# A change to a kernel

A Trainium2 kernel in raw Bass. Each change is traced through the code before it is run; then its result is given, and at the end why.

## The inputs

From the reference program:

~~~python
D_MODEL = 1024
BATCH = 1
SEQ = 256
DEPTH = 1
DEC_BATCH = 8
DEC_SEQ = 1
PAST_LEN = 1024
PAGE_SIZE = 128
HEAD_DIM = 64
NSA_HEADS = 8
NSA_GROUPS = 2
NSA_HPG = NSA_HEADS // NSA_GROUPS
CMP_BLK = 32
CMP_STRIDE = 16
SEL_BLK = 64
N_SEL = 16
WINDOW = 512
MOBA_HEADS = 8
MOBA_BLK = 256
MOBA_TOPK = 3
N_BUCKETS = 32
MAX_DISTANCE = 1024
PEER_HEADS = 8
PEER_N_KEYS = 128
PEER_HALF = 128
PEER_TOPK = 16
N_EXPERTS = PEER_N_KEYS * PEER_N_KEYS
NSA_QB = 64
MOBA_QB = 16
PEER_BLK = 256
DN_ALPHA = (2 * DEPTH) ** 0.25
DN_BETA = (8 * DEPTH) ** -0.25
LN_EPS = 1e-5
NEG = -1e30
SPLIT_SIZES = (NSA_HEADS * HEAD_DIM, 4 * NSA_GROUPS * HEAD_DIM, 2 * NSA_GROUPS * HEAD_DIM,
               3 * NSA_HEADS, MOBA_HEADS * HEAD_DIM, 2 * MOBA_HEADS * HEAD_DIM, 2 * D_MODEL)
N_IN = sum(SPLIT_SIZES)
kernel_name = 'hybrid_nsa_moba_peer_step'
_drawn_inputs = setup_inputs
def setup_inputs(seed: int = 0) -> dict:
    key = jax.random.key(seed)
    ks = jax.random.split(key, 24)
    f32 = jnp.float32
    n_pages = PAST_LEN // PAGE_SIZE
    n_pool = (DEC_BATCH * n_pages * 5) // 4
    win_len = min(WINDOW, PAST_LEN)
    def nrm(k, shape, scale):
        return jax.random.normal(k, shape, f32) * scale
    page_table = jax.random.permutation(ks[5], n_pool)[:DEC_BATCH * n_pages].reshape(DEC_BATCH, n_pages).astype(jnp.int32)
    return {
        'x_prompt': nrm(ks[0], (BATCH, SEQ, D_MODEL), 1.0),
        'x_sample': nrm(ks[1], (DEC_BATCH, DEC_SEQ, D_MODEL), 1.0),
        'cache_nsa': nrm(ks[2], (DEPTH, n_pool, PAGE_SIZE, 4, NSA_GROUPS, HEAD_DIM), 1.0),
        'cache_moba': nrm(ks[3], (DEPTH, n_pool, PAGE_SIZE, 2, MOBA_HEADS, HEAD_DIM), 1.0),
        'state_nsa_win': nrm(ks[4], (DEPTH, DEC_BATCH, win_len, 2, NSA_GROUPS, HEAD_DIM), 1.0),
        'page_table': page_table,
        'w_in': nrm(ks[6], (DEPTH, D_MODEL, N_IN), D_MODEL ** -0.5),
        'nsa_cmp_pe': nrm(ks[7], (DEPTH, 2, CMP_BLK, HEAD_DIM), 0.02),
        'nsa_cmp_w': nrm(ks[8], (DEPTH, 2, CMP_BLK, HEAD_DIM, HEAD_DIM), (CMP_BLK * HEAD_DIM) ** -0.5),
        'w_branch_a': nrm(ks[9], (DEPTH, NSA_HEADS * HEAD_DIM, D_MODEL), (NSA_HEADS * HEAD_DIM) ** -0.5),
        'w_branch_b': nrm(ks[10], (DEPTH, MOBA_HEADS * HEAD_DIM, D_MODEL), (MOBA_HEADS * HEAD_DIM) ** -0.5),
        'w_out': nrm(ks[11], (DEPTH, D_MODEL, D_MODEL), DN_BETA * D_MODEL ** -0.5),
        'ln1_g': 1.0 + nrm(ks[12], (DEPTH, D_MODEL), 0.02),
        'ln1_b': nrm(ks[13], (DEPTH, D_MODEL), 0.02),
        'peer_wq': nrm(ks[14], (DEPTH, D_MODEL, PEER_HEADS * 2 * PEER_HALF), D_MODEL ** -0.5),
        'peer_keys': nrm(ks[15], (DEPTH, PEER_HEADS, 2, PEER_N_KEYS, PEER_HALF), PEER_HALF ** -0.5),
        'peer_u': nrm(ks[16], (DEPTH, N_EXPERTS, D_MODEL), D_MODEL ** -0.5),
        'peer_v': nrm(ks[17], (DEPTH, N_EXPERTS, D_MODEL), DN_BETA),
        'ln2_g': 1.0 + nrm(ks[18], (DEPTH, D_MODEL), 0.02),
        'ln2_b': nrm(ks[19], (DEPTH, D_MODEL), 0.02),
        'rel_bias': nrm(ks[20], (N_BUCKETS, NSA_HEADS + MOBA_HEADS), 0.5),
    }
def setup_inputs(seed=0):
    import zlib
    import numpy as np
    out = dict(_drawn_inputs(seed))
    spreads = {}
    factors = {'nsa_cmp_pe': 3.829, 'ln2_g': 2.91, 'ln2_b': 2.842}
    for name, (base, spread) in spreads.items():
        noise = np.random.default_rng([zlib.crc32(name.encode()), seed]).standard_normal(out[name].shape)
        drawn = base * np.exp(spread * noise) if base else spread * noise
        out[name] = jnp.asarray(drawn.astype(out[name].dtype))
    for name, factor in factors.items():
        out[name] = (out[name] * factor).astype(out[name].dtype)
    return out
~~~

## The kernel

This version passes the check below. Parts that the changes do not touch are left out, as marked.

~~~python
import math
from contextlib import ExitStack
import concourse.bass as bass
from concourse import mybir
F32 = mybir.dt.float32
U32 = mybir.dt.uint32
I32 = mybir.dt.int32
ALU = mybir.AluOpType
ACT = mybir.ActivationFunctionType
AXX = mybir.AxisListType.X
P = 128
D = 1024
KD = D // P
TP = 256
NB = 8
T = TP + NB
HD = 64
NPAIR = 4
PAST = 1024
# ... lines 20 to 22 left out
NCMP_D = PAST // 16 - 1
# ... lines 24 to 27 left out
ROWS = NB * 8
TOPK = 16
NH = 8
T_QA, T_QB, T_KC, T_VC, T_KS, T_VS, T_KW, T_VW, T_KB, T_VB, T_GATE, T_MRG = 0, 4, 8, 9, 10, 11, 12, 13, 14, 18, 22, 23
# ... lines 32 to 34 left out
W_CONV = T_MRG
W_MRG = W_CONV + 2
W_BRANCH = W_MRG + 16
# ... lines 38 to 41 left out
PGRING = 3
PGW = 640
STRIP = 32
# ... lines 45 to 55 left out
C_ID = 0
C_ONE = C_ID + P
C_MASKC = C_ONE + P
C_HM = C_MASKC + 2
C_GSUM = C_HM + 8
C_SELB = C_GSUM + ROWS
# ... lines 62 to 69 left out
C_B24 = C_M24 + 8
C_KRED = C_B24 + 3
C_HMM = C_KRED + 8
C_SELM = C_HMM + 8
NCONST = C_SELM + 8
def ring_slots():
    slots, before, loads, last, count = [], [], [], {}, {}
# ... lines 77 to 87 left out
        last[slot] = n
# ... lines 89 to 98 left out
class Chain:
    def __init__(self, eng, sem):
        self.eng, self.sem, self.base, self.off = eng, sem, 0, 0
# ... lines 102 to 105 left out
    def loose(self, ins):
        self.off += 1
        ins.then_inc(self.sem, 1)
    def settle(self):
        self.eng.wait_ge(self.sem, self.base + self.off)
# ... lines 111 to 116 left out
def hybrid_layer(nc, a):
    ctx = ExitStack()
    with ctx:
        def sb(name, shape, dt=F32):
            return ctx.enter_context(nc.sbuf_tensor(name, shape, dt))
        def sem(name):
            return ctx.enter_context(nc.semaphore(name))
        cst = sb("cst", [P, NCONST])
# ... lines 125 to 131 left out
        ps = ctx.enter_context(nc.psum_tensor("ps", [P, 8, 512], F32))
# ... lines 133 to 136 left out
        small = sb("small", [P, 128])
        ident = cst[:, C_ID:C_ID + P]
        feat = feat_r[:, :].rearrange("p (n t) -> p n t", t=T)
# ... lines 140 to 151 left out
        biasd = big[:, 5376:7426].rearrange("p (m k) -> p m k", m=2)
        win_v = big[:, 8192:12288].rearrange("p (b c d) -> p b c d", b=NB, c=4)
        win_k = big[:, 12288:16384].rearrange("p (b k) -> p b k", b=NB)
        w_out = [big[:, at:at + 4 * D].rearrange("p (n k) -> p n k", n=4) for at in (12288, 8192)]
        pm = big[:, 0:1025]
# ... lines 157 to 159 left out
        pc = big[0:ROWS, 2563:2626]
# ... lines 161 to 163 left out
        pTc = big[0:NCMP_D, 3906:3970]
# ... lines 165 to 168 left out
        kc_dk = sb("kc_dk", [P, NB * NCMP_D])
# ... lines 170 to 172 left out
        vc_dn = x_flat[0:NCMP_D, NKV * P:NKV * P + NB * P].rearrange("p (b c) -> p b c", b=NB)
        o_part = big[:, 7426:7682]
        new_m, own_m, own_n = big[0:NB, 5376:5888], big[0:NB, 5888:6400], big[0:4 * NB, 6400:6528]
        imp, seg, blk = big[0:ROWS, 7682:7745], big[0:ROWS, 7745:7801], big[0:ROWS, 7801:7849]
# ... lines 177 to 181 left out
        vc_dT = xT_r[:, 0:NB * NCMP_D]
        kcx = feat_r[:, T_MRG * T:T_MRG * T + 576].rearrange("p (c g k) -> p c g k", c=2, g=2)
        other = x_flat[:, NKV * P:NKV * P + 2 * NB * NCMP_D].rearrange("p (c b n) -> p c b n", c=2, b=NB)
        other_p = x_flat[:, 2816:2850].rearrange("p (c n) -> p c n", c=2)
        qbd_m = xT_r[:, 0:NB * P].rearrange("p (b j r) -> p b j r", b=NB, j=NPAIR)
        qa_r = sb("qa_r", [P, NB * ROWS])
        qbd_a = qa_r[:, :].rearrange("p (b r) -> p b r", b=NB)
        ez = sb("ez", [P, 2 * ROWS + P])
        gz = sb("gz", [24, ROWS])
# ... lines 191 to 235 left out
        proj_sb, gates_sb = sem("proj_sb"), sem("gates_sb")
# ... lines 237 to 242 left out
        oT_mm, oT_v = sem("oT_mm"), sem("oT_v")
# ... lines 244 to 248 left out
        strips_zero = sem("strips_zero")
        qbd_sb, ez_sb, sd_mm = (sem(n) for n in ("qbd_sb", "ez_sb", "sd_mm"))
        dmax_sb, dexp_sb, imp_rd, imp_mm, pd_sb, pdt_mm, pdt_sb, pnew_mm, pnz_sb = (
            sem(n) for n in ("dmax_sb", "dexp_sb", "imp_rd", "imp_mm", "pd_sb", "pdt_mm", "pdt_sb", "pnew_mm", "pnz_sb"))
# ... lines 253 to 259 left out
        idx_st, idx_go = sem("idx_st"), sem("idx_go")
        uv_in = [sem(f"uv_in{i}") for i in range(SLOTS)]
        dot_sb, v_used, gel_sb = sem("dot_sb"), sem("v_used"), sem("gel_sb")
        ss_out, ss_in = sem("ss_out"), sem("ss_in")
        diag_sb, nm_sb, y_sb, dve_go = sem("diag_sb"), sem("nm_sb"), sem("y_sb"), sem("dve_go")
# ... lines 265 to 272 stand in the diff
        out_w, out_kv, out_y = sem("out_w"), sem("out_kv"), sem("out_y")
        dve_own, pool_own, act_own = sem("dve_own"), sem("pool_own"), sem("act_own")
        block = ctx.enter_context(nc.Block())
        def kind_of(s):
# ... lines 277 to 295 left out
        def _(sp):
            sp.dma_start(xT_r[:, :], a["xT"]).then_inc(xT_in, 16)
            def weight(n):
                if W_BEFORE[n] is not None:
                    sp.wait_ge(w_used, W_BEFORE[n] + 1)
                sp.dma_start(ring[:, W_SLOT[n], :], a["wall"][n]).then_inc(w_in[W_SLOT[n]], 16)
            for n in range(RING):
                weight(n)
            sp.dma_start(cst[:, :], a["consts"]).then_inc(cst_in, 16)
            turns = W_MRG // RING
# ... lines 306 to 310 left out
            for n in range(turns * RING, W_MRG):
                weight(n)
# ... lines 313 to 321 left out
            for half in range(2):
                if half == 0:
                    load_chunk(0, 0, 0, 0, None)
                    sp.dma_start(a["win_sample"][:, 0:511, :], a["win_state"][:, 1:512, :]).then_inc(out_w, 16)
                    sp.wait_ge(w_used, W_MRG)
                    load_chunk(0, 1, 0, 1, None)
                    for n in range(W_MRG, W_MRG + PGRING):
                        weight(n)
                with sp.Fori(1 - half, NB // 2) as i:
                    for r in range(2):
                        load_chunk(0, i * 2 + r, 4 * half, r, i + NB // 2 * half)
            sp.wait_ge(s_sb_, 4 * NPAIR - 1)
# ... lines 334 to 351 stand in the diff
            sp.wait_ge(out_kv, 16 * 9)
            sp.dma_start(x_n[:, 0:2, :], a["x_prompt"].rearrange("(t p) d -> p t d", p=P)).then_inc(x_in, 16)
            sp.dma_start(x_n[0:NB, 2, :], a["x_sample"]).then_inc(x_in, 16)
            sp.dma_start(lnT[:, :, :], a["ln1_T"]).then_inc(lnT_in, 16)
            for c in range(2):
                sp.dma_start(keysT[c], a["keysT"][:, 8 * c:8 * c + 8, :]).then_inc(keys_in, 16)
            for n in range(W_Q, W_Q + 2):
                weight(n)
            for i, nm in enumerate(("ln1_g", "ln1_b", "ln2_g", "ln2_b")):
                sp.dma_start(ln_rows[:, i, :], a[nm].broadcast_to([P, D])).then_inc(ln_in, 16)
            for n in range(W_Q + 2, NW):
                weight(n)
# ... lines 364 to 376 left out
            with nc.allow_non_contiguous_dma(reason="a small re-layout"):
# ... lines 378 to 390 left out
        def _(pool):
# ... lines 392 to 395 left out
            with pool.Fori(0, NB * NPG - 2 * (T_MRG // 2)) as g:
                load_segment(pool, g, ct_in)
            pool.dma_start(bias_p, a["bias_p"].rearrange("p (h k) -> p h k", h=16)).then_inc(bias_in, 16)
            pool.wait_ge(w_used, W_MRG)
            pool.memset(qz[:, :, :, :], 0.0).then_inc(qz_zero, 1)
            pool.dma_start(biasd, a["bias_d"].rearrange("p (m k) -> p m k", m=2)).then_inc(biasd_in, 16)
            pool.dma_start(win_k, a["win_kT"].rearrange("b p k -> p b k")).then_inc(winpg_in, 16)
            pool.dma_start(win_v, a["win_vr"].rearrange("b p c -> p b c")).then_inc(winpg_in, 16)
            pool.wait_ge(qz_zero, 1)
            def stage_q(j, first):
                for m, tile in ((0, T_QA), (1, T_QB)):
                    done = (qza_sb, qzb_sb)[m]
                    if not first:
                        pool.wait_ge(qk_mm, j * 4 + (m - 1))
                    for r in range(2):
                        pool.tensor_copy(qz[r * HD:(r + 1) * HD, m:m + 1, r, :],
                                         feat[r * HD:(r + 1) * HD, bass.ds(j + tile, 1), 0:TP]).then_inc(done, 1)
            pool.wait_ge(proj_sb, T_MRG + 2)
# ... lines 414 to 420 left out
            for r in range(2):
                rows = slice(r * HD, (r + 1) * HD)
                for j in range(NPAIR):
                    st = j * STRIP + r
                    own(pool.tensor_scalar(qm[rows, st:st + (P + 2) * 7 + 1:P + 2], feat[rows, T_QB + j, TP:T], SCALE, None, ALU.mult))
                    st = j + 4 * r
                    own(pool.tensor_scalar(qa_r[rows, st:st + 72 * 7 + 1:72], feat[rows, T_QA + j, TP:T], SCALE, None, ALU.mult))
            own.settle()
            pool.engine_nop().then_inc(qbd_sb, 1)
# ... lines 430 to 460 left out
        def _(act):
            act.sem_inc(proj_sb, 2)
            act.wait_ge(pt_in, 16)
            with act.Fori(0, T_MRG // 2) as i:
                for j in range(2):
                    load_segment(act, i * 2 + (NB * NPG - 2 * (T_MRG // 2) + j), cta_in)
                    act.wait_ge(w_used, i * 2 + (j + 1))
                    nc.scalar.copy(feat[:, bass.ds(i * 2 + j, 1), :], ps[:, j:j + 1, 0:T]).then_inc(proj_sb, 1)
            act.wait_ge(w_used, T_MRG)
            nc.scalar.copy(feat[:, T_GATE, :], ps[:, 0, 0:T]).then_inc(proj_sb, 1)
            act.wait_ge(proj_sb, T_MRG + 2)
            for c in range(2):
                for g in range(2):
                    for r in range(2):
                        nc.scalar.copy(kcx[r * HD:(r + 1) * HD, c, g, 0:TP // 2],
                                       feat[g * HD:(g + 1) * HD, T_KC + c, r:TP:2]).then_inc(kcx_sb, 1)
            nc.scalar.activation(feat[:, T_GATE, :], feat[:, T_GATE, :], ACT.Sigmoid).then_inc(gates_sb, 1)
# ... lines 478 to 494 left out
            for c in range(2):
                act.wait_ge(w_used, W_CONV + c + 1)
                for g in range(2):
# ... lines 498 to 500 left out
                    nc.scalar.copy(other[dst, c, :, :], ps[src, 4 + 2 * c + g, :].rearrange("p (b n) -> p b n", b=NB)[:, :, lo:lo + NCMP_D]
                                   ).then_inc(csh_sb, 1)
            def exps(u, s):
                act.wait_ge(mx_sb, u + 1)
                w = NCMP_P if s == 0 else None
                for t in range(2):
                    for r in range(2):
# ... lines 508 to 513 left out
                        nc.scalar.activation(v, v, ACT.Exp, bias=small[:, 8 * (s % 2) + i:8 * (s % 2) + i + 1],
                                             accum_out=small[:, 8 * (s % 2) + 4 + i:8 * (s % 2) + 5 + i]).then_inc(exp_sb, 1)
# ... lines 516 to 524 left out
                        exps(j * 4 + (s + 1), (s + 1) % 4)
            exps(0, 0)
            with act.Fori(0, NPAIR - 1) as j:
                body(j, False)
            body(NPAIR - 1, True)
# ... lines 530 to 536 stand in the diff
            done = 0
            for i, v in enumerate((pc, pm, psl, pw)):
                for _ in range(EXP_AFTER[i]):
                    merge_copy(done)
                    done += 1
                act.wait_ge(dmax_sb, i + 1)
# ... lines 543 to 555 stand in the diff
                r = P if tt < 2 else NB
                act.wait_ge(var_sb, n + 3)
                nc.scalar.sqrt(stats[0:r, 15:16], stats[0:r, 14:15]).then_inc(std_sb, 1)
            def features(tt):
                act.wait_ge(hT_mm, tt + 1)
# ... lines 561 to 573 left out
            def first_scores(n):
                act.wait_ge(sc0_mm, n + 1)
                at = rest[:, n, :] if n < 2 else scores[:, n * P:(n + 1) * P]
                nc.scalar.copy(at, ps[:, 2 + n % 2, 0:P]).then_inc(sc0_sb, 1)
# ... lines 578 to 600 left out
            def weights(g, q, weight_of, sample=False):
# ... lines 602 to 608 left out
                own.settle()
                for s in range(UNROLL):
                    out, src = (diag[:, q, s, 0:NB], cst[:, C_KRED:C_KRED + NB]) if sample else (diag[:, q, s, :], ident)
# ... lines 612 to 667 left out
        def _(pe):
            mm, tp = nc.tensor.matmul, nc.tensor.transpose
            pe.wait_ge(xT_in, 16)
            def proj_body(it, tiles):
                for j in range(tiles):
                    pe.wait_ge(w_in[j], it * 16 + 16)
                    pe.wait_ge(proj_sb, it * RING + (j + 1))
# ... lines 675 to 681 left out
            pe.wait_ge(proj_sb, T_MRG + 2)
# ... lines 683 to 698 left out
            pe.wait_ge(ct_in, 16 * (NB * NPG - 2 * (T_MRG // 2)))
            pe.wait_ge(cta_in, 16 * 2 * (T_MRG // 2))
            pe.wait_ge(kcx_sb, 8)
            pe.wait_ge(pe_in, 16)
            for c in range(2):
# ... lines 704 to 707 left out
                for i in range(8):
                    w = ring[:, W_SLOT[n], i * P:(i + 1) * P]
                    for g in range(2):
                        mm(ps[:, 4 + 2 * c + g, :].rearrange("p (a n) -> p a n", n=8), w, ct[:, :, c, g, i, :], start=(i == 0), stop=(i == 7))
                    last = mm(ps[:, 1 + c, 0:36].rearrange("p (g n) -> p g n", g=2), w,
# ... lines 713 to 718 left out
            for b in range(NB):
                last = tp(ps[0:NCMP_D, 2 + b // 4, (b % 4) * P:(b % 4 + 1) * P], vc_dT[:, b * NCMP_D:(b + 1) * NCMP_D], ident)
            last.then_inc(vct_mm, 1)
            def keys(s, j):
                if s == 0:
                    return kc_p[:, 0, 0:NCMP_P]
                return feat[:, {1: T_KS, 2: T_KW, 3: T_KB + j}[s], 0:TP]
            def scores(u, j, s):
# ... lines 727 to 734 left out
                for r in range(2):
                    q = qz[:, 1 if s == 3 else 0, r, :]
                    if s == 0:
                        for t in range(2):
                            i = t * 2 + r
                            last = mm(ps[:, bank, i * NCMP_P:(i + 1) * NCMP_P], q[:, t * P:(t + 1) * P], k, start=True, stop=True)
                    else:
                        mm(ps[:, bank, r * TP:(r + 1) * TP], q[:, P:TP], k, start=True, stop=True)
                        last = mm(ps[:, bank + 1, r * P:(r + 1) * P], q[:, 0:P], k[:, 0:P], start=True, stop=True)
# ... lines 744 to 758 left out
            def values(u, j, s):
# ... lines 760 to 764 left out
                for r in range(2):
                    hs = slice(r * HD, (r + 1) * HD)
                    if s == 0:
                        for t in range(2):
                            last = mm(out[:, (t * 2 + r) * HD:(t * 2 + r + 1) * HD], pT[0:NCMP_P, r * 256 + t * P:r * 256 + (t + 1) * P],
# ... lines 770 to 773 left out
                    mm(o1, pT[:, r * 384:r * 384 + P], v(0), start=True, stop=False)
                    mm(o1, pT[:, r * 384 + P:r * 384 + 2 * P], v(1), start=False, stop=True)
                    last = mm(out[:, r * HD:(r + 1) * HD], pT[:, r * 384 + 2 * P:r * 384 + 3 * P], v(0), start=True, stop=True)
                last.then_inc(pv_mm, 1)
            def decode_scores(c):
                half, b = divmod(c, NB)
                if c == 0:
                    pe.wait_ge(qbd_sb, 1)
                if c == NB:
                    pe.wait_ge(kev_sb, 1)
                pe.wait_ge(kv_in[c % 2], 64 * (c // 2 + 1))
                f, l = b == 0, b == NB - 1
                chunk = pages[:, (c % 2) * 4:(c % 2) * 4 + 4, :]
                for j in range(NPAIR):
                    strip = slice(j * STRIP, (j + 1) * STRIP)
                    mm(ps[strip, (5, 7)[half], :], qbd_m[:, b, j, :], chunk[:, :, j * P:(j + 1) * P], start=f, stop=l, tile_position=(0, j * STRIP))
                at = b // 4 * STRIP
                mm(ps[at:at + STRIP, (6, 5)[half], :], qbd_a[:, b, at:at + STRIP], chunk[:, :, 512:640], start=b % 4 == 0, stop=b % 4 == 3,
                   tile_position=(0, at)).then_inc(kv_used[c % 2], 1)
            scores(0, 0, 0)
            pe.wait_ge(vct_sb, 1)
            for u in range(4 * NPAIR):
                if u + 1 < 4 * NPAIR:
                    scores(u + 1, (u + 1) // 4, (u + 1) % 4)
                rows_to_columns(u, u % 4)
# ... lines 799 to 805 stand in the diff
                for i in range(4):
# ... lines 807 to 824 stand in the diff
                if i == 0:
                    pe.wait_ge(xT_in, 32)
                if i >= 2:
                    pe.wait_ge(proj_sb, T_MRG + 2 + (i - 1))
# ... lines 829 to 853 stand in the diff
                mm(ps[0:NB, 3, :], cst[:, C_ZE + 7 - b:C_ZE + 15 - b], sel_m[:, b % 2, :], start=b == 0, stop=b == NB - 1).then_inc(oc_mm, 1)
                if b == 0:
                    for at, t in ((0, T_VS), (2, T_VW)):
                        for g in range(2):
                            mm(ps[0:4 * NB, 2, g * HD:(g + 1) * HD], pnz[:, at + g, :], smp_n[:, t - KV0, g * HD:(g + 1) * HD], start=False, stop=False)
                    mm(ps[0:NB, 3, :], ident[0:NB, 0:NB], new_m, start=False, stop=False)
            for b in range(NB):
# ... lines 861 to 867 stand in the diff
                    for k in range(STRIPS):
                        g = first + k
                        if g % 2 == 0:
                            pe.wait_ge(vp_in[b % 2][g // 2], 32 * (b // 2 + 1))
                        mm(ps[strip[k], moba, :], pTm[:, g, rb], held[:, g, 0:512], start=first == 0, stop=first > 0, tile_position=(0, k * STRIP))
                    for k in range(STRIPS):
                        g = first + k
                        x = mm(ps[strip[k], nsa, 0:P], pTs[:, g, rb], held[:, g, 512:640], start=first == 0, stop=False, tile_position=(0, k * STRIP))
                        if g % 2 == 1:
                            x.then_inc(vp_used[g // 2], 1)
                for k in range(STRIPS):
                    mm(ps[strip[k], nsa, 0:P], pTw[:, k, rb], win_v[:, b, k, :], start=False, stop=k > 0, tile_position=(0, k * STRIP))
                on = ps[strip[0], nsa, 0:P]
# ... lines 881 to 887 stand in the diff
            def branch(n, cols, done):
                w = W_BRANCH + n
                for m in range(2):
                    for k in range(4):
                        last = mm(ps[:, 4 + 2 * (n % 2) + m, cols], ring[:, W_SLOT[w], (m * 4 + k) * P:(m * 4 + k + 1) * P], oT[:, m * 4 + k, cols],
                                  start=(k == 0), stop=(k == 3))
                last.then_inc(done, 1)
            first, others = slice(0, P), slice(P, T)
            for n in range(8):
                w = W_BRANCH + n
# ... lines 898 to 907 left out
            for c in range(2):
                pe.wait_ge(wo_in[c], 16)
                for k in range(KD):
                    last = mm(ps[:, c, :], mT[:, k, first], w_out[c][:, :, k * P:(k + 1) * P], start=(k == 0), stop=(k == KD - 1))
# ... lines 912 to 920 left out
            def features_times(n, cols, done):
                w = W_Q + n
                for k in range(KD):
                    last = mm(ps[:, n % 2, cols], ring[:, W_SLOT[w], k * P:(k + 1) * P], xT[:, k, cols], start=(k == 0), stop=(k == KD - 1))
                last.then_inc(done, 1)
# ... lines 926 to 933 left out
            def first_keys(n):
# ... lines 935 to 937 left out
                mm(ps[:, 2 + n % 2, first], qT2[:, n % 2, first], keys_of(n), start=True, stop=True).then_inc(sc0_mm, 1)
# ... lines 939 to 967 left out
            for n in range(8):
                if n >= 2:
                    pe.wait_ge(mixt_sb, n - 1)
                for k in range(KD):
                    last = mm(ps[:, n % 2, others], w_out[n // 4][:, n % 4, k * P:(k + 1) * P], mT[:, k, others], start=(k == 0), stop=(k == KD - 1))
# ... lines 973 to 1040 left out
        def _(dve):
            own = Chain(dve, dve_own)
            v = nc.vector
            TT, TS, STT = v.tensor_tensor, v.tensor_scalar, v.scalar_tensor_tensor
# ... lines 1045 to 1058 left out
            for r in range(2):
# ... lines 1060 to 1065 left out
                for i, t in ((1, T_KS), (2, T_KW)):
                    own.loose(STT(put(i)[:, 4 * r:4 * r + 4, :], q(T_QA), SCALE,
                        feat[rows, t:t + 1, TP:T].broadcast_to([HD, 4, NB]), ALU.mult, ALU.mult))
            own.loose(TT(gz[:, :].rearrange("p (b h) -> p b h", h=8), feat[0:24, T_GATE, TP:T].unsqueeze(2).broadcast_to([24, NB, 8]),
                   cst[0:24, C_M24:C_M24 + 8].unsqueeze(1).broadcast_to([24, NB, 8]), ALU.mult))
            own.settle()
            v.engine_nop().then_inc(ez_sb, 1)
            for c in range(2):
                dve.wait_ge(csh_sb, 4 * (c + 1))
                half = [slice(g * HD, (g + 1) * HD) for g in range(2)]
                for g in range(2):
                    own.loose(TT(kc_p[half[g], c, :], ps[half[g], 1 + c, 19 * g:19 * g + 17], other_p[half[g], c, :], ALU.add))
                own.settle()
                for g in range(2):
                    dst = (kc_dk[:, :], vc_dT)[c].rearrange("p (b n) -> p b n", b=NB)
                    STT(dst[half[g]], ps[half[g], 4 + 2 * c + g, :].rearrange("p (b n) -> p b n", b=NB)[:, :, g:g + NCMP_D],
                        kc_p[half[g], c, 16:17], other[half[g], c, :, :], ALU.add, ALU.add).then_inc(comp_sb, 1)
                own(TS(kc_p[:, c, 0:NCMP_P], kc_p[:, c, 0:NCMP_P], kc_p[:, c, 16:17], None, ALU.add))
                v.engine_nop().then_inc(comp_sb, 1)
            dve.wait_ge(vct_mm, 1)
            own.loose(v.tensor_copy(vc_pn[:, :], ps[0:NCMP_P, 1, 0:P]))
            for i in range(2):
                own.loose(v.tensor_copy(vc_dn[:, 4 * i:4 * i + 4, :].rearrange("p b c -> p (b c)"), ps[0:NCMP_D, 2 + i, :]))
            own.settle()
            v.engine_nop().then_inc(vct_sb, 1)
            dve.wait_ge(bias_in, 16)
            def add_bias(u, j, s):
# ... lines 1093 to 1096 left out
                buf, mx = s_p[:, b, :], small[:, 8 * b:8 * b + 4]
                if s == 0:
                    for t in range(2):
                        own.loose(STT(buf[:, t * 30:(t + 1) * 30].rearrange("p (r n) -> p r n", r=2),
                            ps[:, bank, t * 30:(t + 1) * 30].rearrange("p (r n) -> p r n", r=2), SCALE,
                            bc_keep[:, :].rearrange("p (t n h) -> p t h n", t=2, h=8)[:, t, bass.ds(j * 2, 2), :], ALU.mult, ALU.add))
                    own.settle()
                    v.tensor_reduce(mx, buf[:, 0:60].rearrange("p (i n) -> p i n", i=4), AXX, ALU.max, negate=True).then_inc(mx_sb, 1)
                    v.engine_nop().then_inc(s_sb_, 1)
                else:
                    h0 = j * 2 + (8 if s == 3 else 0)
                    bias = bias_p[:, bass.ds(h0, 2), :]
                    own.loose(STT(buf[:, 0:512].rearrange("p (r k) -> p r k", r=2), ps[:, bank, :].rearrange("p (r k) -> p r k", r=2), SCALE,
                        bias, ALU.mult, ALU.add))
                    own.loose(STT(buf[:, 512:768].rearrange("p (r k) -> p r k", r=2), ps[:, bank + 1, 0:256].rearrange("p (r k) -> p r k", r=2), SCALE,
                        bias_p[:, bass.ds(h0, 2), P:TP], ALU.mult, ALU.add))
                    own.settle()
                    own(v.tensor_reduce(mx[:, 2:4], buf[:, 0:512].rearrange("p (i n) -> p i n", i=2), AXX, ALU.max, negate=True))
                    v.tensor_reduce(mx[:, 0:2], buf[:, 512:768].rearrange("p (i n) -> p i n", i=2), AXX, ALU.max, negate=True).then_inc(mx_sb, 1)
                    v.engine_nop().then_inc(s_sb_, 1)
            def weigh(u, j, s):
# ... lines 1118 to 1125 left out
                sums, wt = small[:, 8 * b + 4:8 * b + 8], small[:, 16:20]
                if s == 0:
                    own(v.reciprocal(wt, sums))
                    own(TT(wt.rearrange("p (t r) -> p t r", t=2), wt.rearrange("p (t r) -> p t r", t=2),
                           cst[:, C_MASKC:C_MASKC + 2].unsqueeze(2).broadcast_to([P, 2, 2]), ALU.mult))
                else:
                    own(v.reciprocal(wt, sums))
                if s < 3:
                    own(TT(wt.rearrange("p (t r) -> p t r", t=2), wt.rearrange("p (t r) -> p t r", t=2),
# ... lines 1135 to 1139 left out
                if s in (0, 3):
                    TT(out, src, wb, ALU.mult).then_inc(o_sb, 1)
                else:
                    own(TT(o_part[:, :].rearrange("p (t r d) -> p t r d", t=2, r=2), src, wb, ALU.mult))
                    TT(out, out, o_part[:, :].rearrange("p (t r d) -> p t r d", t=2, r=2), ALU.add).then_inc(o_sb, 1)
            def key_half(half):
                dve.wait_ge(kv_used[1], 4 * (half + 1))
                lo = slice(half * 512, (half + 1) * 512)
                mo, se = ps[:, (5, 7)[half], :], ps[0:ROWS, (6, 5)[half], :]
                dve.wait_ge(biasd_in, 16)
                own.loose(v.tensor_reduce(small[:, 48 + 2 * half:50 + 2 * half], mo.rearrange("p (n k) -> p n k", k=256), AXX, ALU.add))
                own.loose(TT(half0[:, 0, :] if half == 0 else pm[:, lo], mo, biasd[:, 1, lo], ALU.add))
                own.loose(TT(half0[0:ROWS, 1, :] if half == 0 else psl[:, lo], se, biasd[0:ROWS, 0, lo], ALU.add))
                if half == 1:
                    own.loose(v.tensor_copy(pm[:, 0:512], half0[:, 0, :]))
                    own.loose(v.tensor_copy(psl[:, 0:512], half0[0:ROWS, 1, :]))
                own.settle()
                v.engine_nop().then_inc(kev_sb, 1)
            add_bias(0, 0, 0)
            for u in range(4 * NPAIR):
# ... lines 1160 to 1162 left out
                if u == NB:
                    key_half(0)
            dve.wait_ge(oT_mm, 1)
            dve.wait_ge(qbd_sb, 1)
            for g in range(4):
                tt, c0 = divmod(g * 4, 8)
# ... lines 1169 to 1189 stand in the diff
            own.loose(TT(pm[:, 1024:1025], small[:, 20:21], biasd[:, 1, 1024:1025], ALU.add))
# ... lines 1191 to 1200 stand in the diff
            own(v.tensor_reduce(blk[:, 0:14], seg[:, :].rearrange("p (n k) -> p n k", k=4), AXX, ALU.add))
            own(v.memset(blk[:, 16:32], 0.0))
            drop_one(R, blk[:, 0:14], 14, blk[:, 17:31], blk[:, 32:46])
            own.loose(TT(psl[:, 0:1024].rearrange("p (n k) -> p n k", k=64), psl[:, 0:1024].rearrange("p (n k) -> p n k", k=64),
                   blk[:, 16:32].unsqueeze(2).broadcast_to([R, 16, 64]), ALU.add))
# ... lines 1206 to 1221 stand in the diff
            own.loose(TS(small[:, 64:72], cst[:, C_HMM:C_HMM + 8], pm[:, 1024:1025], None, ALU.mult))
            for i, p_new in enumerate((psl[:, 1024:1025], pw[:, 512:513])):
# ... lines 1224 to 1229 stand in the diff
                of = ps[:, 7 * half, :].rearrange("p (g j b r) -> p g j b r", g=4, j=NPAIR, r=2)
                for j in range(NPAIR):
                    own.loose(v.tensor_copy(to[:, :, :, j, :], of[:, :, j, 0:NB, :]))
            own.loose(v.tensor_copy(pTs, ps[:, 2, :].rearrange("p (g r) -> p g r", r=ROWS)))
            own.loose(v.tensor_copy(pTw, ps[:, 6, 0:256].rearrange("p (g r) -> p g r", r=ROWS)))
            own.loose(v.tensor_copy(pTc, ps[0:NCMP_D, 6, 256:320]))
# ... lines 1236 to 1242 stand in the diff
            TT(pnz[:, :, :].rearrange("p i (b j) -> p i b j", j=4), sm[0:NB, 104:120].rearrange("p (i j) -> p i j", j=4).unsqueeze(2).broadcast_to([NB, 4, NB, 4]),
               cst[0:NB, C_DIAG:C_DIAG + 8].unsqueeze(1).unsqueeze(3).broadcast_to([NB, 4, NB, 4]), ALU.mult).then_inc(pnz_sb, 1)
            def own_columns(b):
                dve.wait_ge(od_mm, b + 1)
                if b >= 2:
# ... lines 1248 to 1255 stand in the diff
            own.loose(v.tensor_copy(own_n, ps[0:4 * NB, 2, 0:P]))
# ... lines 1257 to 1263 stand in the diff
            def gate_sum(n, cols, done):
                bank = 4 + 2 * (n % 2)
                own.loose(TT(mT[:, n, cols], ps[:, bank, cols], feat[:, T_MRG + n, cols], ALU.mult))
                own.loose(TT(mtmp[:, cols], ps[:, bank + 1, cols], feat[:, T_MRG + 8 + n, cols], ALU.mult))
                own.settle()
                own(TT(mT[:, n, cols], mT[:, n, cols], mtmp[:, cols], ALU.add))
                dve.sem_inc(done, 1)
# ... lines 1271 to 1276 left out
            own.settle()
            v.engine_nop().then_inc(oTd_sb, 1)
            def gate_sum_others(lo, hi):
                for n in range(lo, hi):
                    dve.wait_ge(w_used, W_BRANCH + n + 1)
# ... lines 1282 to 1284 left out
            for c in range(2):
                half = slice(c * 512, (c + 1) * 512)
                dve.wait_ge(out0_mm, c + 1)
                own(STT(x_n[:, 0, half], x_n[:, 0, half], ALPHA, ps[:, c, :], ALU.mult, ALU.add))
                own.loose(v.bn_stats(stats1[:, 0, 6 * c:6 * c + 6], x_n[:, 0, half]))
            own.settle()
            own(v.bn_aggr(mean_var[:, 0, :], stats1[:, 0, :].rearrange("p (a b) -> p a b", a=2)))
            TS(dev1[:, 1, 0:1], mean_var[:, 0, 1:2], EPS, None, ALU.add).then_inc(var_sb, 1)
            gate_sum_others(0, 1)
            dve.wait_ge(std_sb, 1)
            own(v.reciprocal(dev1[:, 1, 0:1], dev1[:, 0, 0:1]))
            TS(x_n[:, 0, :], x_n[:, 0, :], mean_var[:, 0, 0:1], dev1[:, 1, 0:1], ALU.subtract, ALU.mult).then_inc(nrm_sb, 1)
            gate_sum_others(1, 8)
            def mix_others(lo, hi):
                for n in range(lo, hi):
                    dve.wait_ge(mixt_mm, n + 1)
                    cols = slice(n * P, (n + 1) * P)
                    own.loose(STT(x_n[:, 1, cols], x_n[:, 1, cols], ALPHA, ps[:, 2 + n % 2, P:2 * P], ALU.mult, ALU.add))
                    own.loose(STT(x_n[0:NB, 2, cols], x_n[0:NB, 2, cols], ALPHA, ps[0:NB, 2 + n % 2, 2 * P:3 * P], ALU.mult, ALU.add))
                    own.settle()
                    dve.sem_inc(mix_sb, 1)
            def other_stats():
# ... lines 1307 to 1310 left out
                own.settle()
# ... lines 1312 to 1314 left out
                own.settle()
                TS(dev1[:, 1, 1:3], mean_var[:, 1:3, 1], EPS, None, ALU.add).then_inc(var_sb, 1)
            def norm_others():
                dve.wait_ge(std_sb, 2)
                own(v.reciprocal(dev1[:, 1, 1:3], dev1[:, 0, 1:3]))
                for tt in (1, 2):
                    r = P if tt < 2 else NB
                    TS(x_n[0:r, tt, :], x_n[0:r, tt, :], mean_var[0:r, tt, 0:1], dev1[0:r, 1, tt:tt + 1], ALU.subtract, ALU.mult).then_inc(nrm_sb, 1)
            def layer_rows(tt):
                r = P if tt < 2 else NB
                own(TT(x_n[0:r, tt, :], x_n[0:r, tt, :], ln_rows[0:r, 0, :], ALU.mult))
                own(TT(x_n[0:r, tt, :], x_n[0:r, tt, :], ln_rows[0:r, 1, :], ALU.add))
                dve.sem_inc(h_sb, 1)
            norms = [2]
            def layer_norm(tt, g, done, src=None):
# ... lines 1330 to 1334 left out
                own.settle()
                own(v.bn_aggr(stats[0:r, 12:14], stats[0:r, 0:12].rearrange("p (a b) -> p a b", a=2)))
                TS(stats[0:r, 14:15], stats[0:r, 13:14], EPS, None, ALU.add).then_inc(var_sb, 1)
                dve.wait_ge(std_sb, norms[0] + 1)
                norms[0] += 1
                own(v.reciprocal(stats[0:r, 14:15], stats[0:r, 15:16]))
                own(TS(xr, src, stats[0:r, 12:13], stats[0:r, 14:15], ALU.subtract, ALU.mult))
                own(TT(xr, xr, ln_rows[0:r, g, :], ALU.mult))
                TT(xr, xr, ln_rows[0:r, g + 1, :], ALU.add).then_inc(done, 1)
            def find(tt, h, part):
                r, c = (P, 0) if tt < 2 else (ROWS_S, 1)
                halves = range(2)
                gv = best[0:r, c, :]
                carry = lambda: dve.sem_inc(dve_go, 1)
                def largest(k):
                    carry()
                    for i in halves:
                        own.loose(v.max(val[0:r, i, k:k + 8], rest[0:r, i, :]))
                    own.settle()
                    carry()
                    for i in halves:
                        own.loose(v.max_index(idu[0:r, i, k:k + 8], val[0:r, i, k:k + 8], rest[0:r, i, :]))
                    own.settle()
# ... lines 1358 to 1406 left out
            def dot(g, q, turn, hrow):
                if not (isinstance(g, int) and g < GROUPS):
                    dve.wait_ge(gel_sb, g + (1 - GROUPS))
                for s in range(UNROLL):
                    slot = (q % TURN_G) * UNROLL + s
                    dve.wait_ge(uv_in[slot], turn * 16 + 16)
                    v.tensor_tensor_reduce(out=uv_rows[:, slot, 0:D], in0=uv_rows[:, slot, 0:D], in1=hrow, scale=1.0, scalar=0.0,
                                           op0=ALU.mult, op1=ALU.add, accum_out=dots[:, q, s:s + 1]).then_inc(dot_sb, 1)
# ... lines 1415 to 1455 left out
            at = own.base + own.off
# ... lines 1457 to 1466 left out
            at = own.base + own.off
# ... lines 1468 to 1591 left out
~~~

## The check

Each version is built for the chip and then run in the instruction-level simulator with its race detector on. The run must end, and the outputs must be finite and agree with the reference within bounds. A version can fail by a data race, a semaphore race, a deadlock, NaN or inf, wrong values, a read of memory that it has not written, or a refusal by the build. The simulator fills memory that was never written with NaN and refuses most reads of bytes that still belong to an earlier tile.

## Change 1, to the kernel above

~~~diff
--- before.py
+++ after.py
@@ -265,8 +265,11 @@
         nrm_sb, csh_sb = sem("nrm_sb"), sem("csh_sb")
         var_sb, std_sb = sem("var_sb"), sem("std_sb")
         mgate_sb, mixt_mm, mixt_sb, kev_sb = (sem(n) for n in ("mgate_sb", "mixt_mm", "mixt_sb", "kev_sb"))
-        MRG_BANK = [(3, 4)[i % 2] if i < 8 else i % 2 for i in range(16)]
-        EXP_AFTER = (1, 2, 2, 2)
+        MRG_AHEAD = 4
+        MRG_BANK = [(3, 4, 3)[i] if i < 3 else i % 2 for i in range(16)]
+        EXP_AFTER = (0, 0, 1, 1)
+        MRG_BEHIND = [(4,), (5, 6), (7,), (8, 9), (10,), (11, 12), (13,), (14, 15)]
+        win_mm = sem("win_mm")
         brt_mm, m0_sb, out0_mm = (sem(n) for n in ("brt_mm", "m0_sb", "out0_mm"))
         q0_mm, q0_sb, sc0_mm, sc0_sb = (sem(n) for n in ("q0_mm", "q0_sb", "sc0_mm", "sc0_sb"))
         wo_in, lnT_in = [sem("wo_in0"), sem("wo_in1")], sem("lnT_in")
@@ -334,18 +337,19 @@
             sp.dma_start(xT2_flat, a["xT"]).then_inc(xT_in, 16)
             load_values(sp, (0, 2), 0)
             load_values(sp, (0, 2), 1)
-            for n in range(W_MRG + PGRING, W_MRG + 8 + PGRING):
+            for n in range(W_MRG + PGRING, W_MRG + MRG_AHEAD + PGRING):
                 weight(n)
             for b in range(2, NB):
                 load_values(sp, (0, 2), b)
-                if W_MRG + 8 + PGRING + b - 2 < W_BRANCH:
-                    weight(W_MRG + 8 + PGRING + b - 2)
+                for i in MRG_BEHIND[b - 2]:
+                    if W_MRG + i + PGRING < W_BRANCH:
+                        weight(W_MRG + i + PGRING)
             def load_out(c):
                 sp.dma_start(w_out[c], a["wall"][W_OUT + 4 * c:W_OUT + 4 * c + 4].rearrange("n p k -> p n k")).then_inc(wo_in[c], 16)
             sp.wait_ge(od_mm, NB - 1)
             for n in range(W_BRANCH, W_OUT):
                 weight(n)
-            sp.wait_ge(sd_mm, 1)
+            sp.wait_ge(win_mm, 1)
             load_out(0)
             sp.wait_ge(od_mm, NB)
             load_out(1)
@@ -530,7 +534,7 @@
             def merge_copy(i):
                 n = W_MRG + i
                 act.wait_ge(w_used, n + 1)
-                if i < 8:
+                if i < MRG_AHEAD:
                     nc.scalar.copy(feat[:, T_MRG + i, :], ps[:, MRG_BANK[i], 0:T]).then_inc(proj_sb, 1)
                 else:
                     nc.scalar.activation(feat[:, T_MRG + i, :], ps[:, MRG_BANK[i], 0:T], ACT.Sigmoid).then_inc(proj_sb, 1)
@@ -543,13 +547,11 @@
                 rows = P if i == 1 else ROWS
                 nc.scalar.activation(v, v, ACT.Exp, bias=small[0:rows, 32 + i:33 + i],
                                      accum_out=small[0:rows, 36 + i:37 + i]).then_inc(dexp_sb, 1)
-            for i in range(done, 8):
+            for i in range(done, MRG_AHEAD):
                 merge_copy(i)
-            for i in range(2):
-                act.wait_ge(proj_sb, T_MRG + 2 + 8)
-                nc.scalar.activation(feat[:, T_MRG + 4 * i:T_MRG + 4 * i + 4, :], feat[:, T_MRG + 4 * i:T_MRG + 4 * i + 4, :], ACT.Sigmoid
-                                     ).then_inc(mgate_sb, 1)
-            for i in range(8, 16):
+            act.wait_ge(proj_sb, T_MRG + 2 + MRG_AHEAD)
+            nc.scalar.activation(feat[:, T_MRG:T_MRG + MRG_AHEAD, :], feat[:, T_MRG:T_MRG + MRG_AHEAD, :], ACT.Sigmoid).then_inc(mgate_sb, 1)
+            for i in range(MRG_AHEAD, 16):
                 merge_copy(i)
             def deviation(n):
                 tt = n
@@ -799,7 +801,6 @@
                 if u:
                     decode_scores(u - 1)
                 values(u, u // 4, u % 4)
-            decode_scores(15)
             pe.wait_ge(o_sb, 4 * NPAIR)
             for g in range(4):
                 tt, c0 = divmod(g * 4, 8)
@@ -807,18 +808,20 @@
                     last = tp(ps[:, g, i * P:(i + 1) * P],
                               o_n[:, tt, 2 * (c0 + i):2 * (c0 + i) + 2, :].rearrange("p h d -> p (h d)"), ident)
             last.then_inc(oT_mm, 1)
-            pe.wait_ge(oT_v, 1)
+            decode_scores(15)
+            halves = [(b, b // 4 * STRIP) for b in (0, 4, 1, 5, 2, 6, 3, 7)]
+            for b, at in halves:
+                mm(ps[at:at + STRIP, 4, 0:NCMP_D], qbd_a[:, b, at:at + STRIP], kc_dk[:, b * NCMP_D:(b + 1) * NCMP_D], start=b % 4 == 0, stop=b % 4 == 3,
+                   tile_position=(0, at))
+            pe.wait_ge(ez_sb, 1)
+            mm(ps[:, 4, 64:65], ez[:, 2 * ROWS:], cst[:, C_ONE:C_ONE + 1], start=True, stop=True)
+            for i in (1, 2):
+                mm(ps[0:ROWS, 4, 64 + i:65 + i], ez[:, (i - 1) * ROWS:i * ROWS], cst[:, C_ONE:C_ONE + 1], start=True, stop=True)
+            mm(ps[0:ROWS, 4, 72:75], gz[:, :], cst[0:24, C_B24:C_B24 + 3], start=True, stop=True).then_inc(sd_mm, 1)
             pe.wait_ge(winpg_in, 32)
-            for b in range(NB):
-                mm(ps[0:ROWS, 6, :], qbd_a[:, b, :], win_k[:, b, :], start=(b == 0), stop=(b == NB - 1))
-            pe.wait_ge(oT_v, 1)
-            for b in range(NB):
-                last = mm(ps[0:ROWS, 0, 0:NCMP_D], qbd_a[:, b, :], kc_dk[:, b * NCMP_D:(b + 1) * NCMP_D], start=(b == 0), stop=(b == NB - 1))
-            pe.wait_ge(ez_sb, 1)
-            mm(ps[:, 1, 0:1], ez[:, 2 * ROWS:], cst[:, C_ONE:C_ONE + 1], start=True, stop=True)
-            for i in (1, 2):
-                mm(ps[0:ROWS, 1, i:i + 1], ez[:, (i - 1) * ROWS:i * ROWS], cst[:, C_ONE:C_ONE + 1], start=True, stop=True)
-            mm(ps[0:ROWS, 1, 8:11], gz[:, :], cst[0:24, C_B24:C_B24 + 3], start=True, stop=True).then_inc(sd_mm, 1)
+            for b, at in halves:
+                last = mm(ps[at:at + STRIP, 6, :], qbd_a[:, b, at:at + STRIP], win_k[:, b, :], start=b % 4 == 0, stop=b % 4 == 3, tile_position=(0, at))
+            last.then_inc(win_mm, 1)
             def merge_gate(i):
                 n = W_MRG + i
                 pe.wait_ge(w_in[W_SLOT[n]], 16 * W_LOADS[n])
@@ -829,25 +832,26 @@
                 for k in range(KD):
                     last = mm(ps[:, MRG_BANK[i], 0:T], ring[:, W_SLOT[n], k * P:(k + 1) * P], xT2[:, k, :], start=(k == 0), stop=(k == KD - 1))
                 last.then_inc(w_used, 1)
-            for i in range(4):
-                merge_gate(i)
+            pe.wait_ge(oT_v, 1)
             pe.wait_ge(imp_rd, 1)
             mm(ps[0:ROWS, 2, 0:NCMP_D], cst[0:ROWS, C_GSUM:C_GSUM + ROWS], pc, start=True, stop=True).then_inc(imp_mm, 1)
-            for i in range(4, 8):
-                merge_gate(i)
+            merge_gate(0)
+            pe.wait_ge(dmax_sb, 1)
+            merge_gate(1)
+            merge_gate(2)
             pe.wait_ge(pd_sb, 1)
             for g in range(NPG):
                 tp(ps[:, 7 * (g // 4), (g % 4) * P:(g % 4 + 1) * P], pm[:, g * P:(g + 1) * P], ident)
                 tp(ps[:, 2, g * ROWS:(g + 1) * ROWS], psl[:, g * P:(g + 1) * P], cst[0:ROWS, 0:ROWS])
             for g in range(4):
                 tp(ps[:, 6, g * ROWS:(g + 1) * ROWS], pw[:, g * P:(g + 1) * P], cst[0:ROWS, 0:ROWS])
+            mm(ps[0:NB, 6, 320:328], cst[:, C_SELM:C_SELM + 8], small[:, 64:72], start=True, stop=True)
+            mm(ps[0:NB, 6, 328:344], cst[0:ROWS, C_SELB:C_SELB + 8], small[0:ROWS, 72:88], start=True, stop=True).then_inc(pnew_mm, 1)
             tp(ps[0:NCMP_D, 6, 256:320], pc, cst[0:ROWS, 0:ROWS]).then_inc(pdt_mm, 1)
-            mm(ps[0:NB, 1, 16:24], cst[:, C_SELM:C_SELM + 8], small[:, 64:72], start=True, stop=True)
-            mm(ps[0:NB, 1, 24:40], cst[0:ROWS, C_SELB:C_SELB + 8], small[0:ROWS, 72:88], start=True, stop=True).then_inc(pnew_mm, 1)
-            pe.wait_ge(proj_sb, T_MRG + 2 + 8)
+            merge_gate(3)
+            pe.wait_ge(proj_sb, T_MRG + 2 + 3)
             pe.wait_ge(pdt_sb, 1)
             pe.wait_ge(pnz_sb, 1)
-            pe.wait_ge(strips_zero, 1)
             def add_own(b):
                 pe.wait_ge(od_sb, b + 1)
                 mm(ps[0:4 * NB, 2, 0:P], cst[:, C_ZJ + 28 - 4 * b:C_ZJ + 60 - 4 * b], sel_n[:, b % 2, :], start=b == 0, stop=b == NB - 1)
@@ -861,7 +865,9 @@
                 rb = slice(b * 8, (b + 1) * 8)
                 moba, nsa = 4 + 2 * (b % 2), 5 + 2 * (b % 2)
                 strip = [slice(k * STRIP, k * STRIP + 8) for k in range(STRIPS)]
-                if b >= 2:
+                if b < 2:
+                    pe.wait_ge(strips_zero, b + 1)
+                else:
                     pe.wait_ge(od_sb, b - 1)
                 held = vpages[b % 2]
                 for first in range(0, NPG, STRIPS):
@@ -881,7 +887,8 @@
                 mm(on, pTc[:, rb], vc_dn[:, b, :], start=False, stop=True).then_inc(od_mm, 1)
                 if b:
                     add_own(b - 1)
-                merge_gate(8 + b)
+                for i in MRG_BEHIND[b]:
+                    merge_gate(i)
             add_own(NB - 1)
             pe.wait_ge(od_sb, NB)
             pe.wait_ge(proj_sb, T_MRG + 2 + 16)
@@ -1169,21 +1176,26 @@
                 own.loose(v.tensor_copy(oT[:, c0:c0 + 4, tt * P:(tt + 1) * P], ps[:, g, :].rearrange("p (k t) -> p k t", k=4)))
             own.settle()
             v.engine_nop().then_inc(oT_v, 1)
-            key_half(1)
             R = ROWS
             sm = small[0:R, :]
             dve.wait_ge(sd_mm, 1)
-            own.loose(v.tensor_copy(small[:, 20:21], ps[:, 1, 0:1]))
-            own.loose(v.tensor_copy(sm[:, 21:23], ps[0:R, 1, 1:3]))
-            own(v.tensor_copy(sm[:, 28:31], ps[0:R, 1, 8:11]))
+            own.loose(TT(pc, ps[0:R, 4, 0:NCMP_D], biasd[0:R, 0, 31:1024:16], ALU.add))
+            own.loose(v.tensor_copy(small[:, 20:21], ps[:, 4, 64:65]))
+            own.loose(v.tensor_copy(sm[:, 21:23], ps[0:R, 4, 65:67]))
+            own.loose(v.tensor_copy(sm[:, 28:31], ps[0:R, 4, 72:75]))
+            own.settle()
+            v.tensor_reduce(sm[:, 32:33], pc, AXX, ALU.max, negate=True).then_inc(dmax_sb, 1)
+            key_half(1)
             def drop_one(rows, score, n, mask, tmp):
                 own(v.tensor_reduce(small[0:rows, 44:45], score, AXX, ALU.min))
                 own(TS(tmp, score, small[0:rows, 44:45], None, ALU.is_equal))
                 own(TT(tmp, tmp, cst[0:rows, C_IDX + 1:C_IDX + 1 + n], ALU.mult))
                 own(v.tensor_reduce(small[0:rows, 45:46], tmp, AXX, ALU.max))
                 own(TS(mask, cst[0:rows, C_IDX + 1:C_IDX + 1 + n], small[0:rows, 45:46], NEG, ALU.is_equal, ALU.mult))
-            own(TT(pc, ps[0:R, 0, 0:NCMP_D], biasd[0:R, 0, 31:1024:16], ALU.add))
-            v.tensor_reduce(sm[:, 32:33], pc, AXX, ALU.max, negate=True).then_inc(dmax_sb, 1)
+            dve.wait_ge(dexp_sb, 1)
+            own(v.reciprocal(sm[:, 40:41], sm[:, 36:37]))
+            own(TS(pc, pc, sm[:, 40:41], None, ALU.mult))
+            v.engine_nop().then_inc(imp_rd, 1)
             drop_one(P, small[:, 48:52], 4, small[:, 52:56], small[:, 56:60])
             own.loose(TT(pm[:, 0:1024].rearrange("p (n k) -> p n k", k=256), pm[:, 0:1024].rearrange("p (n k) -> p n k", k=256),
                    small[:, 52:56].unsqueeze(2).broadcast_to([P, 4, 256]), ALU.add))
@@ -1191,10 +1203,6 @@
             own.settle()
             dve.wait_ge(dmax_sb, 1)
             v.tensor_reduce(small[:, 33:34], pm, AXX, ALU.max, negate=True).then_inc(dmax_sb, 1)
-            dve.wait_ge(dexp_sb, 1)
-            own(v.reciprocal(sm[:, 40:41], sm[:, 36:37]))
-            own(TS(pc, pc, sm[:, 40:41], None, ALU.mult))
-            v.engine_nop().then_inc(imp_rd, 1)
             dve.wait_ge(imp_mm, 1)
             own(v.tensor_copy(imp[:, :], ps[0:R, 2, 0:NCMP_D]))
             own(TT(seg[:, :], imp[:, 4:60], imp[:, 3:59], ALU.add))
@@ -1206,16 +1214,18 @@
             own.loose(TT(psl[:, 1024:1025], sm[:, 21:22], biasd[0:R, 0, 1024:1025], ALU.add))
             own.settle()
             v.tensor_reduce(sm[:, 34:35], psl, AXX, ALU.max, negate=True).then_inc(dmax_sb, 1)
+            dve.wait_ge(win_mm, 1)
             own.loose(TT(pw[:, 0:512], ps[0:R, 6, :], biasd[0:R, 0, 512:1024], ALU.add))
             own.loose(TT(pw[:, 512:513], sm[:, 22:23], biasd[0:R, 0, 1024:1025], ALU.add))
             own.settle()
             v.tensor_reduce(sm[:, 35:36], pw, AXX, ALU.max, negate=True).then_inc(dmax_sb, 1)
+            dve.wait_ge(dexp_sb, 2)
+            own.loose(TS(pc, pc, sm[:, 28:29], None, ALU.mult))
+            own(v.reciprocal(small[:, 41:42], small[:, 37:38]))
+            own.loose(TS(pm, pm, small[:, 41:42], None, ALU.mult))
             dve.wait_ge(dexp_sb, 4)
-            own.loose(v.reciprocal(small[:, 41:42], small[:, 37:38]))
             own(v.reciprocal(sm[:, 42:44], sm[:, 38:40]))
             own(TT(sm[:, 42:44], sm[:, 42:44], sm[:, 29:31], ALU.mult))
-            own.loose(TS(pc, pc, sm[:, 28:29], None, ALU.mult))
-            own.loose(TS(pm, pm, small[:, 41:42], None, ALU.mult))
             own.loose(TS(psl, psl, sm[:, 42:43], None, ALU.mult))
             own.loose(TS(pw, pw, sm[:, 43:44], None, ALU.mult))
             own.settle()
@@ -1224,6 +1234,8 @@
                 own.loose(TS(sm[:, 72 + 8 * i:80 + 8 * i], cst[0:R, C_HM:C_HM + 8], p_new, None, ALU.mult))
             own.settle()
             v.engine_nop().then_inc(pd_sb, 1)
+            dve.wait_ge(proj_sb, T_MRG + 2 + 2)
+            v.memset(ps[:, 4:6, :], 0.0).then_inc(strips_zero, 1)
             dve.wait_ge(pdt_mm, 1)
             for half in range(2):
                 to = pTm[:, 4 * half:4 * half + 4, :].rearrange("p g (b j r) -> p g b j r", b=NB, j=NPAIR)
@@ -1236,7 +1248,7 @@
             own.settle()
             v.engine_nop().then_inc(pdt_sb, 1)
             dve.wait_ge(pnew_mm, 1)
-            own(v.tensor_copy(sm[0:NB, 96:120], ps[0:NB, 1, 16:40]))
+            own(v.tensor_copy(sm[0:NB, 96:120], ps[0:NB, 6, 320:344]))
             own.loose(TT(new_m.rearrange("p (m d) -> p m d", m=8), smp_n[:, T_VB - KV0:T_VB - KV0 + 4, :].rearrange("p n (r d) -> p (n r) d", r=2),
                sm[0:NB, 96:104].unsqueeze(2).broadcast_to([NB, 8, HD]), ALU.mult))
             own.settle()
@@ -1248,8 +1260,7 @@
                     dve.wait_ge(oc_mm, b - 1)
                 own(TT(sel_n[:, b % 2, :], ps[:, 5 + 2 * (b % 2), 0:P], cst[:, C_MN:C_MN + P], ALU.mult))
                 TT(sel_m[:, b % 2, :], ps[:, 4 + 2 * (b % 2), :], cst[:, C_MM:C_MM + 512], ALU.mult).then_inc(od_sb, 1)
-            dve.wait_ge(proj_sb, T_MRG + 2 + 8)
-            v.memset(ps[:, 4:8, :], 0.0).then_inc(strips_zero, 1)
+            v.memset(ps[:, 6:8, :], 0.0).then_inc(strips_zero, 1)
             for b in range(NB):
                 own_columns(b)
             dve.wait_ge(oc_mm, NB)
@@ -1257,7 +1268,7 @@
             own.loose(v.tensor_copy(own_m, ps[0:NB, 3, :]))
             own.settle()
             v.engine_nop().then_inc(or_sb, 1)
-            dve.wait_ge(mgate_sb, 2)
+            dve.wait_ge(mgate_sb, 1)
             dve.wait_ge(proj_sb, T_MRG + 2 + 16)
             dve.wait_ge(out_kv, 16 * 9)
             first, others = slice(0, P), slice(P, T)
~~~

### Trace

1. Hunks in order.
 - Constants: MRG_AHEAD=4, MRG_BANK becomes 3,4,3 then i%2, EXP_AFTER=(0,0,1,1), MRG_BEHIND, new semaphore `win_mm`.
 - SP: four merge weights ahead, the others through MRG_BEHIND; `load_out(0)` waits on `win_mm`.
 - ACT: four plain copies, one joint sigmoid, twelve direct sigmoids.
 - PE, first part: `decode_scores(15)` after the oT transposes; compressed scores and self scores in bank 4; window scores in bank 6 by column strips; `sd_mm` is split.
 - PE, second part: importance product, then gates 0 to 2, transposes, new-key products in bank 6, gate 3.
 - PE value loop: waits `strips_zero` b+1, gates from MRG_BEHIND.
 - DVE: `pc` before `key_half(1)`, earlier `imp_rd`, split normalisation, memsets of banks 4:6 and 6:8, `mgate_sb` wait 1.

2. Could the first write of bank 4 hit a pending reader? PE passed `pe.wait_ge(o_sb, 4 * NPAIR)` = 16 first, so every value product has been weighed by DVE. That depends on its probabilities having been copied and its scores evacuated. The oT transposes fill banks 0 to 3 and DVE reads those while PE is in 4, 5, 6 and 7. Bank 6 held the half-0 selection scores, read before `kev_sb`, which PE waits for at c == NB. Closed.

3. Are the strips equivalent? The `qa_r` columns are `j + 4*r + 72*b` = 64b + 8b + head, so batch b fills rows 8b to 8b+7. Batches 0..3 lie in rows 0..31 and 4..7 in 32..63. Order is 0,4,1,5,2,6,3,7; start is set at b=0 and b=4, stop at 3 and 7. Two accumulation groups are open in one bank but in different quadrants. The Trainium skill's PSUM page says clearing is per bank and written quadrant, so they are independent. It also lets different column tiles use one bank together. Row tile is 0 for both. Closed.

4. The self-score product `ps[:, 4, 64:65]` has start=True and clears all four quadrants' bits. The strips are finished, bits are cleared but not data, and each later product is a single start/stop. Columns are 0..62, 64, 65, 66 and 72..74: disjoint, and DVE reads exactly these. `ez_sb` covers both `ez` and `gz`. Closed.

5. DVE reads bank 4 after `sd_mm`. `pc` reads `biasd`; `key_half(0)` already waited `biasd_in`. Could `key_half(1)` now overwrite `pc`? It writes `pm` at big 0:1025, `psl`, and small 50:52. `pc` starts at 2563. With `psl` and `pw` 1025 and 513 wide, 1025+1025+513 = 2563 fits just before it. The definition of `half0` is left out. It is only read in this call, but `pc` would now precede that read. `half0` was filled at u == 8 while biases of 16*256 = 4096 columns were still used through u = 15; the bias placement is also left out. No printed line shows an overlap.

6. ACT and DVE exchange. DVE raises `dmax_sb` to 1; ACT has zero copies due and exponentiates `pc`, `dexp_sb`=1. DVE normalises and gives `imp_rd`. PE, past `oT_v`, runs the importance product in bank 2 and then gate 0 in bank 3. DVE raises `dmax_sb` to 2 before waiting for `imp_mm`. ACT does `pm`, `dexp_sb`=2, then copy 0, which needs gate 0. DVE gives 3; ACT does `psl`, then copy 1 needing gate 1, which needs only `dmax_sb` 1. DVE needs `win_mm` for 4, signalled before any gate. ACT does `pw`, `dexp_sb`=4. No cycle.

7. Is gate 1 safe in bank 4? The four DVE reads are settled before the reduction that raises `dmax_sb`, and PE waits for it. Gate 2 returns to bank 3 and waits `proj_sb` T_MRG+2+1, copy 0. Gate 3 is in bank 1, whose transposes DVE drained before `oT_v`. Gate 4 goes to bank 0 after `pdt_sb`. Gate 5 waits four copies, hence copy 3 in bank 1; gate 6 waits five, hence copy 4 in bank 0. Gate 15 waits fourteen, hence copy 13 in bank 1. Closed.

8. Bank 3 then becomes the own-column sum. PE waits `T_MRG + 2 + 3`, so copies 0, 1 and 2 have finished. Bank 2 is drained by the copy into `pTs` before `pdt_sb`. Closed.

9. Early multiplication of `pc` by the gate: might PE still read `pc` for importance? DVE waited `imp_mm` before building `imp`, ahead of it. `pm` is scaled after `dexp_sb` 2, with its reciprocal in an `own` call. Everything settles before `pd_sb`. Closed.

10. New-key products use bank 6 columns 320:344. Transposes fill 0:256 and 256:320. 344 is within 512. The start bits do not erase earlier transposed data, and nothing accumulates. The products precede the transpose carrying `pdt_mm`; matmuls finish in program order, so DVE does not read bank 6 while PE writes it. The operands, small 64:72 and 72:88, are under `pd_sb`. The read `ps[0:NB, 6, 320:344]` follows `pnew_mm`. Closed.

11. Memset 4:6 waits `T_MRG + 2 + 2`, so copy 1 has read bank 4; bank 5 was read in `key_half(1)`. PE is meanwhile in 0, 2, 6, 7, 3 or 1. Memset 6:8 follows the settled copies from 6 and 7 and the `own` read of the new-key values. PE batch 0 uses banks 4 and 5 at `strips_zero` 1; batch 1 uses 6 and 7 at 2. Both increments come from DVE with settled work between. Batches 2 and up wait `od_sb` b-1. Closed.

12. Weights. Initial gates 0..2; SP then loads 3..6. Gates 0 to 3 precede the loop. Batch 0 uses 4, batch 1 uses 5 and 6, batch 2 uses 7, loaded after gate 4 if reuse is three behind. SP at b=2 loads 7; b=3 loads 8,9; b=4 loads 10; b=5 loads 11,12; b=6 loads 13; b=7 loads 14,15, behind gates 11,12 of batch 5. Batch 7 needs 14,15. MRG_BEHIND holds 4..15 once each, total 12. SP reaches b=7 through value slots freed by batch 5, so no cycle. The slot table and `load_values` bodies are left out.

13. Sigmoid coverage: tiles 0..3 are copied raw, then one call after four copies; 4..15 get it directly. One `mgate_sb` increment meets the wait of 1. The joint call also follows gate 3, which needs no later ACT work. Closed.

14. `load_out(0)` writes big 12288:16384, exactly `win_k`. `win_mm` is on the last window product, so the wait moved with the read. `load_out(1)` writes `win_v` after all `od_mm`. Could a hidden waiter use `oT_mm` as proof that `decode_scores(15)` is finished, or `sd_mm` as proof of window reads? The printed `oT_mm` waiter is DVE, and `key_half` itself waits `kv_used[1]` 8. The value-load waits are omitted, leaving some risk and no shown fault.

15. No shown order, bank, count or value breaks. The riskiest new access is the memset of banks 4:6 behind gate 1 in bank 4, closed by `dve.wait_ge(proj_sb, T_MRG + 2 + 2)`. The forecast is a pass, with the omitted value-load waits as the main doubt.

Verdict before the run: it passes the check (chance of passing: 77 in 100).

### Result

The version passed the check. It also gave the right result on a Trainium2 chip.

## Why change 1 passed

A near version failed with a data race:

~~~text
PsumBankConflict: PSUM bank conflict (core 0): DVE READ(ps) and the earlier PE WRITE(ps) both use PSUM bank 6, partitions 0-31, and nothing orders them: the earlier instruction is PE instruction #688 and engine DVE is only synchronized with PE instructions through #687.
Prior Instruction I-4781 :  PE Matmult out=[dt.float32@ps_set+3392:[[4096, 8], [1, 8]]] in=[dt.float32@small_set+64:[[128, 128], [1, 8]], dt.float32@cst_set+1104:[[1112, 128], [1, 8]]] start_tensor_calc=True stop_tensor_calc=True tile_size=(128, 32) tile_position=(0, 0) 
[cut]
~~~

From that version to this one:

~~~diff
--- before.py
+++ after.py
@@ -846,7 +846,7 @@
             for g in range(4):
                 tp(ps[:, 6, g * ROWS:(g + 1) * ROWS], pw[:, g * P:(g + 1) * P], cst[0:ROWS, 0:ROWS])
-            tp(ps[0:NCMP_D, 6, 256:320], pc, cst[0:ROWS, 0:ROWS]).then_inc(pdt_mm, 1)
             mm(ps[0:NB, 6, 320:328], cst[:, C_SELM:C_SELM + 8], small[:, 64:72], start=True, stop=True)
             mm(ps[0:NB, 6, 328:344], cst[0:ROWS, C_SELB:C_SELB + 8], small[0:ROWS, 72:88], start=True, stop=True).then_inc(pnew_mm, 1)
+            tp(ps[0:NCMP_D, 6, 256:320], pc, cst[0:ROWS, 0:ROWS]).then_inc(pdt_mm, 1)
             merge_gate(3)
             pe.wait_ge(proj_sb, T_MRG + 2 + 3)
~~~

The easiest place to break is PSUM bank 6. The change moves the new-key products from bank 1 into bank 6, columns 320:344, beside the transposes of `pw` (0:256) and `pc` (256:320). DVE waits `pdt_mm`, then copies bank 6 into `pTw` and `pTc`; only later does it wait `pnew_mm`. So both products must be finished when `pdt_mm` rises. The line `tp(ps[0:NCMP_D, 6, 256:320], pc, cst[0:ROWS, 0:ROWS]).then_inc(pdt_mm, 1)` stands last, and the Trainium skill's TensorE page says matmuls complete in program order.

In the near version that transpose came before the products. The message names a PE write at `ps_set+3392`, which is 6*512 + 320: the product `ps[0:NB, 6, 320:328]`. DVE is synchronized only through #687, likely the `pc` transpose, while the write is #688. The DVE read is likely the `pTw` copy, the first bank 6 read after `pdt_mm`. The columns are disjoint, but the PSUM page's collision rule goes by bank and quadrant, which decides the case and agrees with the message.

In the kernel before the change the products also followed the `pdt_mm` signal. They wrote bank 1, which DVE, having read its self scores long before, did not read again until after `pnew_mm`.

The trace in hindsight. The forecast was right. Step 10 decided it: it states that the products precede the transpose carrying `pdt_mm` and that matmuls finish in program order, which is what the near version lacked. Step 15 ranks the memset of banks 4:6 as the riskiest access; the near run broke at bank 6 instead, already closed in step 10. Steps 5, 12 and 14 rested on left-out lines: the placement of `half0` and the biases, the slot table, and the `load_values` waits. The pass and the correct chip result show no fault from these in the runs made; the left-out lines themselves stay unseen.

When PE results move into a PSUM bank whose other columns another engine reads after a semaphore, check that the increment sits on the last PE write to that bank and quadrant before that read, on a later PE matmul or transpose, or on a PE drain after it, or that another wait orders the read after that write, even where the columns are disjoint.
